# A change to a kernel

A Trainium2 kernel in Tile. Each change is traced through the code before it is run; then its result is given, and at the end why.

## The inputs

From the reference program:

~~~python
D_MODEL = 1024
BATCH = 1
SEQ = 512
DEPTH = 1
EPS = 1e-6
D_MIX = D_MODEL
HG_HEADS = 4
HG_DK = 128
HG_DV = 128
HG_WIDTH = HG_HEADS * HG_DV
HG_CHUNK = 64
NSA_HEADS = 8
NSA_KV_GROUPS = 2
NSA_HD = 64
NSA_WIDTH = NSA_HEADS * NSA_HD
NSA_KV = NSA_KV_GROUPS * NSA_HD
CMP_BLOCK = 32
CMP_STRIDE = 16
CMP_HIDDEN = 256
SEL_BLOCK = 64
N_SEL = 16
WINDOW = 512
Q_BLOCK = 128
ROPE_THETA = 10000.0
N_EXPERTS = 64
TOP_K = 8
N_GROUPS = 8
TOPK_GROUPS = 4
EXPERT_HIDDEN = 256
SHARED_HIDDEN = 256
ROUTED_SCALE = 2.5
EXPERT_BLOCK = 128
IN_SPLITS = (HG_WIDTH,) * 4 + (NSA_WIDTH,) + (NSA_KV,) * 6 + (3 * NSA_HEADS,)
IN_COLS = 4 * HG_WIDTH + NSA_WIDTH + 6 * NSA_KV + 3 * NSA_HEADS
DEPTH_2 = 2
HEAD_DIM = 64
N_Q_HEADS = 8
N_KV_HEADS = 2
ATTN_WIDTH = N_Q_HEADS * HEAD_DIM
KV_WIDTH = N_KV_HEADS * HEAD_DIM
LRU_HEADS = 4
LRU_WIDTH = LRU_HEADS * HEAD_DIM
CONV_GROUPS = 4
CONV_WIDTH = CONV_GROUPS * HEAD_DIM
MIX_WIDTH = ATTN_WIDTH + LRU_WIDTH + CONV_WIDTH
WINDOW_2 = 128
def setup_inputs(seed=0):
    out = dict(first_inputs(seed))
    for name, value in second_inputs(seed + 1).items():
        if name != "x":
            out[name + "_2"] = value
    return out
def setup_inputs(seed=0):
    import zlib
    import numpy as np
    out = dict(_drawn_inputs(seed))
    spreads = {}
    factors = {'norm1_g': 2.745,
     'hg_norm_g': 5.719,
     'cmp_pos_k': 8.0,
     'cmp_b1_k': 44.363,
     'cmp_b1_v': 43.662,
     'attn_sinks_2': 3.595,
     'lru_gate_a_b_2': 25.472,
     'lru_gate_x_b_2': 8.0,
     'g_final_2': 8.108,
     'cmp_pos_v': 6.705,
     'norm2_g': 3.924}
    for name, (base, spread) in spreads.items():
        noise = np.random.default_rng([zlib.crc32(name.encode()), seed]).standard_normal(out[name].shape)
        drawn = base * np.exp(spread * noise) if base else spread * noise
        out[name] = __import__('jax').numpy.asarray(drawn.astype(out[name].dtype))
    for name, factor in factors.items():
        out[name] = (out[name] * factor).astype(out[name].dtype)
    return out
~~~

## The kernel

This version passes the check below. Parts that the changes do not touch are left out, as marked.

~~~python
from contextlib import nullcontext
import numpy as np
import concourse.bass as bass
import concourse.tile as tile
from concourse import mybir
F32 = mybir.dt.float32
F32R = mybir.dt.float32r
BF = mybir.dt.bfloat16
I32 = mybir.dt.int32
U8 = mybir.dt.uint8
U32 = mybir.dt.uint32
AF = mybir.ActivationFunctionType
OP = mybir.AluOpType
AX = mybir.AxisListType
S = 512
D = 1024
KT = 8
EPS = 1e-6
# ... lines 19 to 24 stand in the diff
         [80] * 6 + [76] * 4 + [72] * 3 + [68] * 5 + [64] * 2 + [60] * 4 + [56] * 4 + [52] * 3 + [48] * 2 +
         [44] * 2 + [40] * 3 + [36] * 2 + [28])
HEAVY = 14
_MID = list(range(FIRST + HEAVY, NE - 1))
RANK = (list(range(FIRST)) + [_MID[i // 2] if i % 2 == 0 else _MID[-1 - i // 2] for i in range(len(_MID))]
        + list(range(FIRST, FIRST + HEAVY)) + [NE - 1])
CAP = [SLOTS[r] for r in RANK]
def const_arrays():
    half = 32
    inv = (10000.0 ** (-np.arange(half, dtype=np.float64) / half)).astype(np.float32)
    ang = (np.arange(S, dtype=np.float32)[None, :] * inv[:, None]).astype(np.float32).astype(np.float64)
    cos, sin = np.cos(ang).astype(np.float32), np.sin(ang).astype(np.float32)
# ... lines 37 to 69 left out
    cpk = np.zeros((128, 270), np.float32)
    cpk[:, 206:270] = np.array(RANK)[None, :]
    cpk[:, 0:128] = np.arange(128)[None, :]
    g = np.arange(8)
    cpk[:, 128:192] = (g[None, :] < g[:, None]).astype(np.float32).reshape(1, 64)
# ... lines 75 to 78 left out
    cpk[:, 192:204] = ids.reshape(128, 12)
    cpk[:, 204] = 512.0 + np.arange(128)
    cpk[:, 205] = -cpk[:, 204]
    cst["cpk"] = cpk
    cst["cap"] = np.broadcast_to(np.array(CAP, np.float32)[None], (128, NE)).copy()
    e = np.arange(NE)
    key = (NE - 1 - e + np.where(e < FIRST, (FIRST - e) << 20, 0)).astype(np.float32)
    kc = np.zeros((NE, NE + 2), np.float32)
    kc[:, :NE] = key[None]
    kc[:, NE] = key
    kc[:, NE + 1] = e
    cst["key"] = kc
    return cst
VEC = {}
def vec_layout(inputs):
    cols, off = [], 0
    def add(name, a):
# ... lines 96 to 99 left out
        cols.append(a)
# ... lines 101 to 120 left out
class Kern:
    def __init__(self, tc, p, dbg=None, stop=None):
        self.tc, self.nc, self.p, self.dbg, self.stop = tc, tc.nc, p, dbg or {}, stop
    def vec(self, name, i=0, n=1):
        o, _ = VEC[name]
        return self.vecs[:, o + i:o + i + n]
    def bank(self, tag):
        return self.ps.tile([128, 512], F32, name="ps_" + tag, tag=tag, bufs=self.banks[tag])
    def after(self, ins):
        return self.tc.issue_after(ins.ins) if ins is not None else nullcontext()
    def mm3(self, ps, ah, al, bh, bl, first, last):
        mm = self.nc.tensor.matmul
        mm(ps, ah, bh, start=first, stop=False)
        mm(ps, ah, bl, start=False, stop=False)
        return mm(ps, al, bh, start=False, stop=last)
    def split(self, src, hi, lo, eng=None):
        self.copied = self.nc.scalar.copy(hi, src)
        self.rest = self.nc.vector.tensor_tensor(lo, src, hi.bitcast(F32), OP.subtract)
    def raw(self):
        return self.wp.tile([128, 2048], F32, name="wraw", tag="wraw", bufs=3)
    def whl(self):
        return (self.wp.tile([128, 1024], F32R, name="whi", tag="whi"),
                self.wp.tile([128, 1024], F32R, name="wlo", tag="wlo"))
# ... lines 144 to 146 left out
    def mod_acc(self, src, cact, col0):
        nc = self.nc
        acc = self.m4.tile([128, 1024], F32, name="macc", tag="macc", bufs=3)
        for k in range(8):
            if self.mslots is not None and self.mcount % 6 < 4:
                w = self.mslots[:, self.mcount % 6]
            else:
                w = self.m4.tile([128, 1024], F32, name="mraw", tag="mraw", bufs=2)
# ... lines 155 to 165 left out
        ps = self.bank(tag)
# ... lines 167 to 174 left out
    def setup(self):
        nc, p, cp = self.nc, self.p, self.cp
        self.vecs = cp.tile([128, p["vec"].shape[1]], F32, name="vecs")
        nc.sync.dma_start(self.vecs, p["vec"])
        self.ident = cp.tile([128, 128], F32, name="ident")
        nc.sync.dma_start(self.ident, p["ident"])
        self.ones = cp.tile([128, 128], F32, name="ones")
        nc.vector.memset(self.ones, 1.0)
        self.eps = cp.tile([128, 1], F32, name="eps")
        nc.vector.memset(self.eps, EPS)
        self.identb = cp.tile([128, 128], BF, name="identb")
        nc.vector.tensor_copy(self.identb, self.ident)
        self.cpk = cp.tile([128, 334], F32, name="cpk")
        self.cact = cp.tile([128, 8], F32, name="cact")
        nc.scalar.activation(self.cact, self.vec("c", 0, 8), AF.Silu)
        self.cact2 = cp.tile([128, 8], F32, name="cact2")
        nc.scalar.activation(self.cact2, self.vec("c_2", 0, 8), AF.Silu)
    def rstd_cols(self, ss, out, first=None):
        nc = self.nc
        with self.after(first):
            sq = nc.scalar.activation(out, ss, AF.Sqrt, bias=self.eps, scale=1.0 / D)
        nc.vector.reciprocal(out, out)
        return sq
    def phase_a(self):
        nc, p, bp = self.nc, self.p, self.bp
        self.w0 = self.load_w(p["w_in"][0], 512, 256)
        xt = self.ap_.tile([128, 4, D], F32, name="xt", tag="tok")
# ... lines 202 to 204 left out
        xT = [self.big.tile([128, 4, S], F32, name="xT0", tag="big") for _ in range(2)]
        acc = self.ppl.tile([128, 2, D], F32, name="acc0", tag="pp")
        for n in range(2):
            for k in range(8):
# ... lines 209 to 211 left out
                w = w2[:, k % 2 * D:k % 2 * D + D]
                self.hold = nc.sync.dma_start(w, p["w_ada"][0, k * 128:(k + 1) * 128, (1 - n) * D:(2 - n) * D])
# ... lines 214 to 218 left out
        ss = bp.tile([128, 4], F32, name="ss1")
        junk = self.ppl.tile([128, 2048], F32, name="junk", tag="pp")
        for i in range(4):
            nc.scalar.activation(junk[:, 0:D], xt[:, i], AF.Square, accum_out=ss[:, i:i + 1])
        rstd = bp.tile([128, 4], F32, name="rstd1")
        self.rstd_cols(ss, rstd)
# ... lines 225 to 239 left out
        self.hh = self.hp.tile([128, KT, S], F32R, name="hh", tag="hh")
        self.hl = self.hp.tile([128, KT, S], F32R, name="hl", tag="hl")
        bs = self.bank("sc")
        self.ps0 = [self.bank("pj") for _ in range(2)]
        for k in range(KT):
# ... lines 245 to 248 left out
            nc.scalar.activation(self.hh[:, k], h, AF.Identity, bias=b)
            nc.vector.scalar_tensor_tensor(self.hl[:, k], h, b, self.hh[:, k].bitcast(F32), op0=OP.add,
                                           op1=OP.subtract)
        for k in range(KT):
            wh, wl = self.wk(self.w0, k)
            for a in range(2):
                c = slice(a * 128, (a + 1) * 128)
                self.mm3(self.ps0[a], wh[:, c], wl[:, c], self.hh[:, k], self.hl[:, k], k == 0, k == KT - 1)
# ... lines 257 to 263 left out
    def split_w(self, wv, n):
        out = []
        for a in range(2):
            hi, lo = self.whl()
            hv = hi[:, :4 * n].rearrange("p (k c) -> p k c", k=4)
            lv = lo[:, :4 * n].rearrange("p (k c) -> p k c", k=4)
            self.split(wv[:, 4 * a:4 * a + 4], hv, lv)
            out.append((hv, lv))
# ... lines 272 to 275 left out
    def fm(self, w, c0, n=128):
        ps = self.bank(self.pj)
        for k in range(KT):
            h, l = self.wk(w, k)
            self.mm3(ps[0:n, :], h[:, c0:c0 + n], l[:, c0:c0 + n], self.hh[:, k], self.hl[:, k], k == 0, k == KT - 1)
        return ps
    def tm(self, w, c0, n, ps, i):
        for k in range(KT):
            h, l = self.wk(w, k)
            t = slice(i * 128, (i + 1) * 128)
            self.mm3(ps, self.hh[:, k, t], self.hl[:, k, t], h[:, c0:c0 + n], l[:, c0:c0 + n], k == 0, k == KT - 1)
# ... lines 287 to 302 left out
    def b_consts(self):
# ... lines 304 to 318 left out
        nc.sync.dma_start(self.cpk[:, 0:270], p["cpk"])
        nc.sync.dma_start(self.cpk[:, 270:334], p["router_bias"][0:1, :].to_broadcast([128, 64]))
# ... lines 321 to 326 left out
        ps = self.bank("pj")
        nc.tensor.matmul(ps, self.rot, src, start=True, stop=True)
# ... lines 329 to 332 left out
    def b_mods(self):
        yield from self.mod_sub(0, 0)
        cols, rows = [], []
        for n in (3, 4, 2, 5):
            for v in self.mod_acc(self.p["w_ada"][0], self.cact, n * D):
                if v is None:
                    yield
            if n in (3, 4):
                t = self.cp.tile([128, 8], F32, name=f"mc{n}")
                self.mod_cols(v, t, self.vec("b_ada", n * 8, 8), "sc")
                cols.append(t)
            else:
                self.row_bc(v, n * D, "sc")
                rows.append(v)
# ... lines 347 to 351 left out
    def kv_proj(self, win):
# ... lines 353 to 361 left out
        for b in range(2):
            ps = self.fm(w, b * 128)
# ... lines 364 to 367 left out
            self.kr.append(k_)
# ... lines 369 to 371 left out
        for i2 in range(2):
            ps = self.bank("pj")
            for ii in range(2):
                self.tm(w, 0, 256, ps[:, ii * 256:(ii + 1) * 256], 2 * i2 + ii)
            nc.scalar.copy(self.vt[:, 2 * i2:2 * i2 + 2], ps[:].rearrange("p (i b c) -> p i b c", i=2, b=2))
            yield
    def gates_proj(self, win):
        nc, mid = self.nc, self.mid
        w = self.load_w(win, 3328, 24)
        ps = self.fm(w, 0, 24)
# ... lines 382 to 384 left out
        ps = self.bank("tr")
# ... lines 386 to 389 left out
    def tok_proj(self, win, dst, c0, fn):
        for c in range(2):
            w = self.load_w(win, c0 + 256 * c, 256)
            for i2 in range(2):
                ps = self.bank("pj")
                for ii in range(2):
                    self.tm(w, 0, 256, ps[:, ii * 256:(ii + 1) * 256], 2 * i2 + ii)
# ... lines 397 to 399 left out
    def phase_b(self):
# ... lines 401 to 405 left out
        for _ in self.hg_levels():
# ... lines 407 to 415 left out
        for n, _ in enumerate(fills()):
# ... lines 417 to 423 left out
        for c in range(2):
# ... lines 425 to 431 left out
            for tt in range(2):
                t = 2 * c + tt
                ps = self.fm(w, tt * 128)
# ... lines 435 to 448 left out
        for _ in hgt:
# ... lines 450 to 454 left out
        oh = [big.tile(F4, F32R, name="oh", tag="big") for _ in range(2)]
# ... lines 456 to 468 left out
        self.hh = self.hp.tile([128, KT, S], F32R, name="h2h", tag="hh")
        self.hl = self.hp.tile([128, KT, S], F32R, name="h2l", tag="hl")
        junk = bp.tile([128, D], F32, name="junk", tag="vt")
# ... lines 472 to 479 left out
        for h in range(2):
            for c in range(4):
                w = self.load_w(p["w_out"][0], 256 * c, 256)
                cs = slice(256 * c, 256 * (c + 1))
# ... lines 484 to 495 left out
            if h:
# ... lines 497 to 500 left out
                self.sha = [self.shared_up(0, ("sc", "sc"), "pv", [mid.tile([128, 512], F32, name="ssa", tag="pt", bufs=3)
                                                                   for _ in range(2)])]
            ss = bp.tile([128, 2], F32, name="ss2", tag="ss2", bufs=2)
            for ii in range(2):
                nc.scalar.activation(junk, self.x1[:, 2 * h + ii], AF.Square, accum_out=ss[:, ii:ii + 1])
            self.rstd_cols(ss, ss)
            h2 = self.ppl.tile([128, 2, D], F32, name="h2", tag="pp")
            for ii in range(2):
                nc.vector.tensor_scalar(h2[:, ii], self.x1[:, 2 * h + ii], ss[:, ii:ii + 1], None, op0=OP.mult)
            hs = slice(h * 256, (h + 1) * 256)
            for k in range(0, KT, 2):
                ps = self.bank("tr")
                for kk in range(2):
                    for ii in range(2):
                        c0 = (2 * kk + ii) * 128
                        nc.tensor.transpose(ps[:, c0:c0 + 128], h2[:, ii, (k + kk) * 128:(k + kk + 1) * 128], self.ident)
                t2 = mid.tile([128, 512], F32, name="h2t", tag=("kraw", "pct")[k // 2 % 2], bufs=1)
                for kk in range(2):
# ... lines 519 to 525 left out
                    self.split(t, self.hh[:, k + kk, hs], self.hl[:, k + kk, hs])
                pb = self.bank("pj" if h else "sc")
                for ii in range(2):
                    for kk in range(2):
                        c0 = (2 * ii + kk) * 128
                        nc.tensor.transpose(pb[:, c0:c0 + 128], t2[:, kk * 256 + ii * 128:kk * 256 + ii * 128 + 128],
                                            self.ident)
                nc.scalar.copy(h2[:, :, k * 128:(k + 2) * 128], pb[:].rearrange("p (i c) -> p i c", i=2))
            if h:
# ... lines 535 to 537 left out
                self.lgT = self.m4.tile([128, S], F32, name="lgT", tag="mraw", bufs=2)[0:64]
                nc.scalar.copy(self.lgT, psr[0:64, :])
            for ii in range(2):
                i = 2 * h + ii
                nc.gpsimd.dma_start(self.h2d[i * 128:(i + 1) * 128, :], h2[:, ii])
        self.dump("x1", self.x1[:])
    def compress(self, win):
# ... lines 545 to 548 left out
        for n, nm in enumerate("kv"):
            ps = self.fm(w, n * 128)
            raw = mid.tile([128, S], F32, name="kcraw", tag="kraw", bufs=1)
            nc.scalar.copy(raw, ps)
            R = self.m4.tile([128, 16, 2, 32], F32, name="R", tag="macc", bufs=3)
# ... lines 554 to 566 left out
        for nm in "kv":
            R = Rs[nm]
            w1 = [self.raw() for _ in range(2)]
# ... lines 570 to 573 left out
            pss = [self.bank("sc") for _ in range(2)]
# ... lines 575 to 608 left out
    def hg_inputs(self, win):
# ... lines 610 to 614 left out
        for c in range(2):
            if c:
                w = self.load_w(win, 768, 256)
            for a in range(2):
                h = 2 * c + a
                ps = self.fm(w, a * 128) if c else self.ps0[a]
# ... lines 621 to 626 left out
        for c in range(2):
            w = self.load_w(win, 256 * c, 256)
            for a in range(2):
                ps = self.fm(w, a * 128)
                nc.scalar.mul(QP[:, 2 * c + a], ps, 128.0 ** -0.5)
    def hg_levels(self):
# ... lines 633 to 639 left out
        def diag_level(li):
            for h in range(4):
                ps = self.bank("tr")
                for i in range(4):
                    t_ = slice(i * 128, (i + 1) * 128)
# ... lines 645 to 652 left out
        for li in range(1, 10):
# ... lines 654 to 679 left out
            for h in range(4):
                th = tv[:, h * hb:(h + 1) * hb]
                qv = QP[:, h].rearrange("p (n two m) -> p n two m", two=2, m=m)
                kv = KS[:, h].rearrange("p (n two m) -> p n two m", two=2, m=m)
                if m == 1:
                    nc.vector.tensor_tensor(qv[:, :, 1, 0], qv[:, :, 1, 0], th[:, :, 0], OP.mult)
                    nc.vector.tensor_tensor(kv[:, :, 0, 0], kv[:, :, 0, 0], th[:, :, 1], OP.mult)
                else:
                    nc.vector.tensor_tensor(qv[:, :, 1], qv[:, :, 1], th[:, :, 0:1].to_broadcast([128, hb, m]), OP.mult)
                    nc.vector.tensor_tensor(kv[:, :, 0], kv[:, :, 0], th[:, :, 1:2].to_broadcast([128, hb, m]), OP.mult)
# ... lines 690 to 702 left out
    def hg_pv(self):
        nc, bp, mid, AO, vh = self.nc, self.bp, self.mid, self.AO, self.vh
        self.hss = bp.tile([128, 4, 4], F32, name="hss")
        for i in range(4):
# ... lines 707 to 712 left out
            for h in range(4):
                junk = mid.tile([128, 128], F32, name="junkh", tag="hdn", bufs=2)
                nc.scalar.activation(junk, self.ohg[:, i, h * 128:(h + 1) * 128], AF.Square, accum_out=self.hss[:, i, h:h + 1])
    def hg_norm(self, Gt):
        nc, p = self.nc, self.p
        ss = self.hss
        ng = self.mid.tile([128, 512], F32, name="ng", tag="kraw", bufs=1)
        nc.gpsimd.dma_start(ng, p["hg_norm_g"][0:1, :].to_broadcast([128, 512]))
        nc.scalar.activation(ss, ss, AF.Sqrt, bias=self.eps, scale=1.0 / 128)
        nc.vector.reciprocal(ss, ss)
        for i in range(4):
            ov = self.ohg[:, i].rearrange("p (h e) -> p h e", h=4)
            nc.vector.tensor_tensor(ov, ov, ss[:, i, :, None].to_broadcast([128, 4, 128]), OP.mult)
            nc.vector.tensor_tensor(Gt[:, i], Gt[:, i], ng, OP.mult)
            nc.vector.tensor_tensor(self.ohg[:, i], self.ohg[:, i], Gt[:, i], OP.mult)
    def nsa_cmp(self, i, qn):
        nc, mid, bp = self.nc, self.mid, self.bp
        t_ = slice(i * 128, (i + 1) * 128)
# ... lines 731 to 757 left out
    def nsa_att(self, i, g, pct, qr):
        nc, mid, bp = self.nc, self.mid, self.bp
        t_ = slice(i * 128, (i + 1) * 128)
        nk = (i + 1) * 128
        gp = slice(g * 64, (g + 1) * 64)
# ... lines 763 to 767 left out
        for b in range(2):
# ... lines 769 to 772 left out
            for t in range(4):
# ... lines 774 to 777 left out
                nc.scalar.activation(pp[:, t, 0:nk], ps[:, 0:nk], AF.Exp, bias=mx[:, t:t + 1], scale=-1.0,
                                     accum_out=sm[:, t:t + 1])
# ... lines 780 to 797 left out
    def row_bc(self, acc, col0, tag):
        nc = self.nc
        b = self.m4.tile([128, D], F32, name="brow", tag="mraw", bufs=2)
        nc.gpsimd.dma_start(b, self.p["b_ada"][0:1, col0:col0 + 1024].to_broadcast([128, 1024]))
        for a in range(2):
            cs = slice(a * 512, (a + 1) * 512)
            ps = self.bank(tag)
            nc.tensor.matmul(ps, self.ones, acc[:, cs], start=True, stop=True)
            nc.vector.tensor_tensor(acc[:, cs], ps, b[:, cs], OP.add)
    def load_gu(self, gu, n=0, first=None):
        nc = self.nc
        if len(gu.shape) == 3:
            gv = gu.rearrange("o k c -> (o k) c").rearrange("(p k) c -> p k c", p=128)
        else:
            gv = gu.rearrange("(k p) c -> p k c", p=128)
        if n % 4 == 0:
            pieces = []
            for a in range(2):
                w = self.raw() if a or first is None else first
                nc.sync.dma_start(w[:].rearrange("p (k c) -> p k c", k=4), gv[:, 4 * a:4 * a + 4])
                pieces += [w[:, 0:1024], w[:, 1024:2048]]
            return pieces
        tag = ("hh", "hl", "tok")[n % 4 - 1]
        w = (self.ap_ if tag == "tok" else self.hp).tile([128, 4096], F32, name="wbig", tag=tag)
        for a in range(2):
            nc.sync.dma_start(w[:, a * 2048:(a + 1) * 2048].rearrange("p (k c) -> p k c", k=4), gv[:, 4 * a:4 * a + 4])
        return [w[:, b * 1024:(b + 1) * 1024] for b in range(4)]
    def load_dn(self, dn, n=0):
        if len(dn.shape) == 3:
            dv = dn.rearrange("o k c -> (o k) c").rearrange("(p k) c -> p k c", p=128)
        else:
            dv = dn.rearrange("(k p) c -> p k c", p=128)
        w = self.raw() if n % 4 == 0 else self.cpool.tile([128, 2048], F32, name="dnraw", tag="dnraw", bufs=DNRAW)
        self.loaded = self.nc.sync.dma_start(w[:].rearrange("p (k c) -> p k c", k=2), dv)
        return w
    def gu_piece(self, raws, n):
        hi, lo = self.whl()
        self.split(raws[n], hi, lo)
        v = "p (k c) -> p k c"
        return hi[:].rearrange(v, k=2), lo[:].rearrange(v, k=2)
    def dn_piece(self, raws, half):
        hi, lo = self.whl()
        v = "p (k c) -> p k c"
        hv, lv = hi[:].rearrange(v, k=2), lo[:].rearrange(v, k=2)
        src = raws[:].rearrange(v, k=2)[:, :, half * 512:(half + 1) * 512]
# ... lines 843 to 847 left out
    def expert_act(self, ps, scale, m, split=None):
        nc, c = self.nc, self.cpool
        s = c.tile([128, 256], F32, name="es", tag="es", bufs=2)[0:m]
        self.silu = nc.scalar.activation(s, ps[0:m, 0:256], AF.Silu)
        a = c.tile([128, 256], F32, name="ea", tag="ea", bufs=2)[0:m]
        self.last = nc.vector.scalar_tensor_tensor(a, s, scale[0:m], ps[0:m, 256:512], op0=OP.mult, op1=OP.mult)
        pst = self.bank("at")
        with self.after(self.mark2):
            for k in range(2):
                nc.tensor.transpose(pst[:, k * 128:k * 128 + m], a[:, k:256:2], self.ident[0:m, 0:m])
        src = pst[:, 0:256].rearrange("p (k t) -> p k t", k=2)[:, :, 0:m]
        if not split:
            af = c.tile([128, 2, 128], F32, name="eaf", tag="eaf", bufs=2)
            self.turned = self.turned[1:] + [nc.scalar.copy(af[:, :, 0:m], src)]
            return af, None, None
        ah = c.tile([128, 2, 128], F32R, name="eah", tag="eaf", bufs=2)
        al = c.tile([128, 2, 128], F32R, name="eal", tag=split)
        self.split(src, ah[:, :, 0:m], al[:, :, 0:m])
        self.turned = self.turned[1:] + [self.copied]
        return None, ah, al
    def shared_up(self, h, banks, tbank, tmp, first=None):
        nc = self.nc
        pss = [self.bank(t) for t in banks]
        for n in range(4):
            with self.tc.issue_after(first) if first is not None and n == 3 else nullcontext():
                gh, gl = self.gu_piece(self.shg, n)
            for ii in range(2):
                t = slice((2 * h + ii) * 128, (2 * h + ii + 1) * 128)
                for j in range(2):
                    k = 2 * n + j
                    self.mm3(pss[ii], self.hh[:, k, t], self.hl[:, k, t], gh[:, j], gl[:, j], k == 0, k == KT - 1)
        ahl = self.m4.tile([128, 2, 2, 2, 128], F32R, name="sha", tag="mraw", bufs=2)
        for ii in range(2):
            s, a = tmp[ii][:, 0:256], tmp[ii][:, 256:512]
            nc.scalar.activation(s, pss[ii][:, 0:256], AF.Silu)
            nc.vector.tensor_tensor(a, s, pss[ii][:, 256:512], OP.mult)
# ... lines 884 to 886 left out
            self.split(pst[:, 0:256].rearrange("p (k t) -> p k t", k=2), ahl[:, 0, ii], ahl[:, 1, ii])
        return ahl
    def shared_down(self):
# ... lines 890 to 892 left out
        ys = [self.m4.tile([128, D], F32, name="sy", tag="macc", bufs=3) if i % 2 else
              c.tile([128, D], F32, name="sy", tag="ey", bufs=2) for i in range(4)]
        for half in range(2):
            cs = slice(half * 512, (half + 1) * 512)
            dh, dl = self.dn_piece(self.shd, half)
            for i in range(4):
                ahl = self.sha[i // 2]
                ps = self.bank("dn")
                for k in range(2):
                    self.mm3(ps, ahl[:, 0, i % 2, k], ahl[:, 1, i % 2, k], dh[:, k], dl[:, k], k == 0, k == 1)
                nc.vector.tensor_tensor(ys[i][:, cs], ps, self.g2[:, cs], OP.mult)
                if half:
                    nc.gpsimd.dma_start(self.accd[1][i * 128:(i + 1) * 128, :], ys[i])
    def phase_c(self):
        nc, p, c = self.nc, self.p, self.cpool
        hh, hl = self.hh, self.hl
        accd = [self.dp.tile([S, D], F32, name=f"acc{n}d") for n in range(2)]
        self.mark = self.mark2 = self.mark3 = None
        self.onesb = c.tile([128, 128], BF, name="onesb")
        self.tri = c.tile([128, 128], BF, name="tri")
        self.iob = c.tile([128, 128], BF, name="iob")
        iof, glow, bias = self.cpk[:, 0:128], self.cpk[:, 128:192].rearrange("p (a b) -> p a b", a=8), self.cpk[:, 270:334]
        self.ids = self.cpk[:, 192:204].rearrange("p (i n) -> p i n", i=4)
        self.dmy = self.cpk[:, 204:206]
        nc.vector.memset(self.onesb, 1.0)
        nc.vector.tensor_scalar(self.tri, iof, self.ids[:, 0, 0:1], None, op0=OP.is_gt)
        nc.vector.tensor_copy(self.iob, iof)
        key = c.tile([NE, NE + 2], F32, name="key")
        nc.sync.dma_start(key, p["key"])
# ... lines 922 to 928 stand in the diff
            self.ring.append(r)
        psl = self.bank("tr")
        for i in range(4):
            nc.tensor.transpose(psl[:, i * 64:(i + 1) * 64], self.lgT[:, i * 128:(i + 1) * 128], self.ident[0:64, 0:64])
        E4 = [128, 4, 64]
        def t4(name, dt=F32):
            return c.tile(E4, dt, name=name, tag=name)
        def f(t_):
            return t_[:].rearrange("p i e -> p (i e)")
        sco = t4("sco")
        sig = nc.scalar.activation(f(sco), psl[:, 0:256], AF.Sigmoid)
        cho = t4("cho")
# ... lines 941 to 951 left out
        nc.vector.tensor_tensor(ce, other, own, OP.is_equal)
# ... lines 953 to 970 left out
        nc.vector.tensor_scalar(f(sel), f(sel), -3e38, None, op0=OP.is_equal)
# ... lines 972 to 980 left out
        self.widx = c.tile([128, NE], F32, name="widx")
        self.iidx = c.tile([128, NE], I32, name="iidx")
# ... lines 983 to 986 left out
        self.sha.append(self.shared_up(1, ("gu", "gu"), "gu", [c.tile([128, 512], F32, name="ssa", tag="th", bufs=2)
                                                               for _ in range(2)], sig.ins))
# ... lines 989 to 991 left out
        for j in range(4):
            nc.tensor.matmul(cps[0:NE, 0:64], self.onesb[:, 0:NE], selb[:, j], start=j == 0, stop=j == 3)
        cpc = self.bank("at")
        for j in range(4):
            nc.tensor.matmul(cpc[0:NE, 0:1], selb[:, j], self.onesb[:, 0:1], start=j == 0, stop=j == 3)
        ccol = c.tile([NE, 2], F32, name="ccol")
        nc.vector.tensor_copy(ccol[:, 0:1], cpc[0:NE, 0:1])
        nc.vector.scalar_tensor_tensor(ccol[:, 1:2], ccol[:, 0:1], 64.0, key[:, NE:NE + 1], op0=OP.mult, op1=OP.add)
        rank = c.tile([NE, NE + 1], F32, name="rank")
        nc.vector.scalar_tensor_tensor(rank[:, 0:NE], cps[0:NE, 0:64], 64.0, key[:, 0:NE], op0=OP.mult, op1=OP.add)
        nc.vector.tensor_scalar(rank[:, 0:NE], rank[:, 0:NE], ccol[:, 1:2], None, op0=OP.is_gt)
        nc.vector.tensor_reduce(rank[:, NE:NE + 1], rank[:, 0:NE], AX.X, OP.add)
        perm = c.tile([NE, NE], F32, name="perm")
        nc.vector.tensor_scalar(perm, self.cpk[0:NE, 206:270], rank[:, NE:NE + 1], None, op0=OP.is_equal)
        for src in (sel, wt):
            pst = self.bank("tr")
            for i in range(4):
                nc.tensor.transpose(pst[0:NE, i * 128:(i + 1) * 128], src[:, i], self.ident)
            sT = c.tile([NE, S], F32, name="sT", tag="tl", bufs=2)
            nc.scalar.copy(sT, pst[0:NE, :])
            pso = self.bank("dn")
# ... lines 1013 to 1016 left out
        self.pos, self.RH = self.positions(sel, selb, NE), self.columns(wt, cho, NE)
# ... lines 1018 to 1020 left out
        nc.tensor.matmul(cpp[0:1, 0:64], key[:, NE + 1:NE + 2], perm, start=True, stop=True)
        nc.tensor.matmul(cpp[0:1, 64:128], ccol[:, 0:1], perm, start=True, stop=True)
        self.order = c.tile([1, NE], I32, name="order")
# ... lines 1024 to 1031 left out
        for n in range(NE):
            if n % 2 == 0 and n + 6 < NE:
                with self.after(self.last):
                    self.slots(n + 6, 2, self.pos, self.RH)
            e = slice(n, n + 1) if n < FIRST else bass.ds(self.order_at(self.order[0:1, n:n + 1]), 1)
            gu = self.load_gu(p["w_exp_gu"][0, e], n)
            dns.append(self.load_dn(p["w_exp_dn"][0, e], n))
            pg = self.routed_up(self.ring[n % 4], gu, CAP[n])
            if n + 4 < NE:
                self.gather(n + 4)
            if pend is not None:
                self.routed_down(*pend[1], dns[n - 1], self.iidx[:, n - 1:n], CAP[n - 1], n - 1)
            pend = e, self.expert_act(pg, self.widx[:, n:n + 1], CAP[n], {NE - 2: "sco", NE - 1: "mk"}.get(n))
        self.routed_down(*pend[1], dns[NE - 1], self.iidx[:, NE - 1:NE], CAP[NE - 1], NE - 1)
        self.fin = self.raw()[:, 0:D]
        with self.after(self.loaded):
            nc.sync.dma_start(self.fin, p["final_g"][None, :].to_broadcast([128, D]))
        self.pre = []
        for c0, ins in zip((0, 2816), self.turned):
# ... lines 1051 to 1056 stand in the diff
                                   skip_runtime_bounds_check_because="the order is a permutation of the experts")
    def gather(self, n):
        self.gather_rows(self.ring[n % 4], self.iidx[:, n:n + 1], CAP[n])
    def gather_rows(self, g, i_ap, cap):
        self.nc.gpsimd.indirect_dma_start(out=g[0:cap], out_offset=None, in_=self.h2d[:],
                                          in_offset=bass.IndirectOffsetOnAxis(ap=i_ap[0:cap], axis=0),
                                          bounds_check=S - 1, oob_is_err=False)
    def positions(self, sel, selb, n):
        nc, c = self.nc, self.cpool
        ps = self.bank("sl")
        for i in range(4):
            for j in range(i + 1):
# ... lines 1069 to 1087 left out
    def slots(self, e0, n, pos, RH):
        ps = self.bank("sl")
        for e in range(e0, e0 + n):
            self.slot_sums(ps[:, (e - e0) * 6:(e - e0) * 6 + 6], pos[:, :, e], RH[:, :, e])
        self.slot_lists(ps, n, self.widx[:, e0:e0 + n], self.iidx[:, e0:e0 + n])
    def slot_sums(self, ps, pos, rh):
        nc = self.nc
        for i in range(4):
            oh = self.cpool.tile([128, 128], BF, name="oh1", tag="oh1", bufs=4)
            nc.vector.tensor_scalar(oh, self.iob, pos[:, i:i + 1], None, op0=OP.is_equal)
            nc.tensor.matmul(ps, oh, rh[:, i], start=i == 0, stop=i == 3)
    def slot_lists(self, ps, n, widx, iidx):
# ... lines 1100 to 1109 left out
        nc.vector.tensor_tensor(iidx, t[:, :, 2], u, OP.add)
    def overflow(self):
        nc, c, p, tc = self.nc, self.cpool, self.p, self.tc
        most = nc.values_load(self.cnt[0:1, 64:65], min_val=0, max_val=S)
        with tc.If(most > 0):
            with tc.For_i(0, NE, 1) as n:
                n_e = nc.values_load(self.cnt[0:1, bass.ds(n, 1)], min_val=0, max_val=S)
                with tc.If(n_e > 0):
                    e = bass.ds(self.order_at(self.order[0:1, bass.ds(n, 1)]), 1)
                    pos = c.tile([128, 4], F32, name="ovp", tag="ovp")
                    nc.vector.tensor_copy(pos, self.pos[:, :, bass.ds(n, 1)].rearrange("p i o -> p (i o)"))
                    rh = c.tile([128, 4, 6], BF, name="ovr", tag="ovr")
                    nc.vector.tensor_copy(rh, self.RH[:, :, bass.ds(n, 1), :].rearrange("p i o n -> p (i o) n"))
                    cap = c.tile([128, 1], F32, name="ovc", tag="ovc")
                    nc.vector.tensor_copy(cap, self.cap[:, bass.ds(n, 1)])
                    nc.vector.tensor_scalar(pos, pos, cap, None, op0=OP.subtract)
                    for r in range(-(-(S - min(CAP)) // 128)):
                        if r:
                            nc.vector.tensor_scalar(pos, pos, -128.0, None, op0=OP.add)
                        ps = self.bank("sl")
                        self.slot_sums(ps[:, 0:6], pos, rh)
                        wi = c.tile([128, 1], F32, name="ovw", tag="ovw")
# ... lines 1132 to 1141 stand in the diff
        tl = c.tile([128, KT, 128], F32R, name="tl", tag="tl", bufs=2)
        for a in range(2):
            ps = self.bank("tr")
            for k in range(4):
                with self.after(self.mark):
                    nc.tensor.transpose(ps[:, k * 128:k * 128 + m], g[0:m, 4 * a + k:D:8], self.ident[0:m, 0:m])
            pv = ps[:].rearrange("p (k t) -> p k t", k=4)[:, :, 0:m]
            self.split(pv, th[:, 4 * a:4 * a + 4, 0:m], tl[:, 4 * a:4 * a + 4, 0:m])
        pg = self.bank("gu")
        for n in range(4):
            gh, gl = self.gu_piece(gu, n)
            self.mark3 = self.copied
            for j in range(2):
                k = 2 * n + j
                mm = self.mm3(pg[0:m], th[:, k, 0:m], tl[:, k, 0:m], gh[:, j], gl[:, j], k == 0, k == KT - 1)
                if k == 2:
                    self.mark = mm
# ... lines 1159 to 1168 stand in the diff
            ps = self.bank("dn")
            if af is None:
                dh, dl = self.dn_piece(dn, half)
                for k in range(2):
                    self.mark2 = self.mm3(ps[0:m], ah[:, k, 0:m], al[:, k, 0:m], dh[:, k], dl[:, k], k == 0, k == 1)
            else:
# ... lines 1175 to 1189 stand in the diff
        hh = self.hp.tile([128, KT, S], F32R, name="dhh", tag="hh")
        hl = self.hp.tile([128, KT, S], F32R, name="dhl", tag="hl")
        w = d.tile([128, 1], F32, name="sqw", tag="sqw", bufs=1)
        seq = [nc.scalar.sqrt(w, self.eps)]
        st = [d.tile([128, 6], F32, name="ss3", tag="ss3", bufs=2) for _ in range(2)]
# ... lines 1195 to 1206 stand in the diff
                for kk in range(2):
                    for i in range(2):
                        c0 = (2 * kk + i) * 128
                        nc.tensor.transpose(ps[:, c0:c0 + 128], area[:, 2 * h + i, (k + kk) * 128:(k + kk + 1) * 128],
                                            self.ident)
                with self.after(seq[-1] if h == 0 else None):
                    cp = nc.scalar.copy(self.xT[:, k:k + 2, h * 256:(h + 1) * 256], ps[:].rearrange("p (k s) -> p k s", k=2))
            if h == 0:
                seq.append(cp)
        def first(h):
            r, q, rq = (st[h][:, 2 * j:2 * j + 2] for j in range(3))
            seq.append(self.rstd_cols(r, r, seq[-1]))
            nc.vector.tensor_tensor(rq, r, r, OP.mult)
            nc.vector.tensor_tensor(q, q, rq, OP.mult)
        def second(h):
            r, q, rq = (st[h][:, 2 * j:2 * j + 2] for j in range(3))
            seq.append(self.rstd_cols(q, q, seq[-1]))
# ... lines 1224 to 1233 left out
        with self.tc.high_priority():
# ... lines 1235 to 1242 left out
            self.norm_half(0, A, B, b0[:, 0:256], hh, hl)
# ... lines 1244 to 1246 left out
            self.norm_half(1, A, B, b1[:, 0:256], hh, hl)
        for h, ps in enumerate((b0, b1)):
            t = self.th("sq", "sq", 3)
# ... lines 1250 to 1255 left out
        self.hh, self.hl = hh, hl
        self.first = 3
    def mod_sub(self, l, s):
        nc, cp = self.nc, self.cp
        src = self.p["w_mod_2"][l]
        res = []
        for n in range(3):
            col0 = (3 * s + n) * D
            acc = None
            for v in self.mod_acc(src, self.cact2, col0):
                acc = v
                if v is None:
                    yield
            t = cp.tile([128, 8], F32, name="modc", tag="modc", bufs=12)
            self.mod_cols(acc, t, self.vec("b_mod", l * 72 + (3 * s + n) * 8, 8), self.mt)
            res.append(t)
# ... lines 1272 to 1281 left out
    def tick(self):
        if self.mg is not None:
# ... lines 1284 to 1288 left out
    def t2(self, name):
        return self.dpool.tile([128, S], F32, name=name, tag="t2", bufs=4)
    def th(self, name, tag, n):
        return self.dpool.tile([128, 256], F32, name=name, tag=tag, bufs=n)
    def new_stats(self):
        self.ssp = []
    def sq_add(self, k, h):
        nc = self.nc
        x = self.xT[:, k, h * 256:(h + 1) * 256]
        t = self.th("sq", "sq", 3)
        nc.scalar.square(t, x)
        if k == 0:
            self.ssq = t
            w = self.dpool.tile([128, 1], F32, name="sqw", tag="sqw", bufs=1)
# ... lines 1303 to 1305 left out
        else:
            self.ssp.append(self.bank("sm"))
# ... lines 1308 to 1311 left out
    def rstd_bank(self, h):
        nc, d = self.nc, self.dpool
        r = d.tile([128, 2], F32, name="rs", tag="rs", bufs=2)
        self.rstd_cols(self.ssp[h][:, 0:2], r)
        ps = self.bank("sm")
# ... lines 1317 to 1320 left out
    def norm_h(self, A, B):
        nc = self.nc
        hh = self.hp.tile([128, KT, S], F32R, name="dhh", tag="hh")
        hl = self.hp.tile([128, KT, S], F32R, name="dhl", tag="hl")
        for h in range(2):
            if h:
                self.rs.append(self.rstd_bank(1))
            self.norm_half(h, A, B, self.rs[h], hh, hl)
        self.hh, self.hl = hh, hl
        self.first = 3
    def norm_half(self, h, A, B, rs, hh, hl):
        nc, hs = self.nc, slice(h * 256, (h + 1) * 256)
        for k in range(KT):
            t = self.th("hn", "hn", 3)
            a, b = A[:, k:k + 1], B[:, k:k + 1]
            nc.vector.scalar_tensor_tensor(t, self.xT[:, k, hs], a, rs, op0=OP.mult, op1=OP.mult)
            nc.scalar.activation(hh[:, k, hs], t, AF.Identity, bias=b)
            self.hold = nc.vector.scalar_tensor_tensor(hl[:, k, hs], t, b, hh[:, k, hs].bitcast(F32), op0=OP.add,
                                                       op1=OP.subtract)
    def fmh(self, w, c0):
        if self.first <= 0:
            return self.fm(w, c0)
        self.first -= 1
        ps = self.bank("fm")
        for h in range(2):
            hs = slice(h * 256, (h + 1) * 256)
            for k in range(KT):
                wh, wl = self.wk(w, k)
                self.mm3(ps[:, hs], wh[:, c0:c0 + 128], wl[:, c0:c0 + 128], self.hh[:, k, hs], self.hl[:, k, hs],
                         k == 0, k == KT - 1)
        return ps
    def ffn(self, gu, dn, G, late):
        nc, d = self.nc, self.dpool
        f0 = 0
        ah, al = self.ah, self.al
        for gi, nf in enumerate((8, 8, 6)):
            n = 0
            for pr in range(nf // 2):
                c0 = (f0 + 2 * pr) * 128
                if self.pre is not None:
                    wg, wu = (self.split_w(w, 256) for w in self.pre)
                    self.pre = None
                else:
                    wg = self.load_w(gu, c0, 256)
                    wu = self.load_w(gu, 2816 + c0, 256)
                for j in range(2):
# ... lines 1367 to 1371 left out
                    self.split(s, ah[:, n], al[:, n])
# ... lines 1373 to 1377 left out
            self.down(dn, f0, list(range(nf)), G, gi == 2)
            f0 += nf
    def down(self, dn, f0, order, G, last):
# ... lines 1381 to 1384 left out
        for h in range(2 if last else 1):
            N = 256 if last else S
            hs = slice(h * 256, h * 256 + N)
            for dp in range(4):
                w = self.raw()
                wv = w[:, :nf * 256].rearrange("p (k c) -> p k c", k=nf)
                nc.sync.dma_start(wv, dn[f0 * 128:(f0 + nf) * 128].rearrange("(k p) c -> p k c", p=128)[:, :, dp * 256:(dp + 1) * 256])
                ps = [self.bank("dn")[:, 0:N], self.bank("dn")[:, 0:N]]
                for b in range(2):
                    k0, k1 = 4 * b, min(4 * b + 4, nf)
                    hi, lo = self.whl()
                    n = k1 - k0
                    hv = hi[:, :n * 256].rearrange("p (k c) -> p k c", k=n)
                    lv = lo[:, :n * 256].rearrange("p (k c) -> p k c", k=n)
                    self.split(wv[:, k0:k1], hv, lv)
                    for j in range(2):
                        cs = slice(j * 128, (j + 1) * 128)
                        for n in range(k0, k1):
                            k = order[n]
                            self.mm3(ps[j], hv[:, k - k0, cs], lv[:, k - k0, cs], ah[:, k, hs], al[:, k, hs],
# ... lines 1405 to 1414 left out
    def d_setup(self):
        nc, p, d = self.nc, self.p, self.cp
# ... lines 1417 to 1440 left out
    def mixer(self, l, G):
        nc, p, d = self.nc, self.p, self.dpool
        win = p["w_in_2"][l]
        wv2 = win.rearrange("(k p) c -> p k c", p=128)
        area = self.ap_.tile([128, 4096], F32, name="mxa", tag="tok")
        q = area[:, 0:2048].rearrange("p (t s) -> p t s", t=4)
        v = area[:, 2048:2560].rearrange("p (i c) -> p i c", i=4)
        kk = self.m4.tile([128, 1024], F32, name="kk", tag="mraw", bufs=2)[:, 0:S]
        swab = self.m4.tile([128, 1024], F32, name="swab", tag="mraw", bufs=2)[:].bitcast(BF).rearrange(
# ... lines 1450 to 1471 left out
        for ps in proj2(768):
# ... lines 1473 to 1475 left out
            lxps.append(t)
        for ps in proj2(1024):
            t = mx("gl")
            nc.scalar.activation(t[:, 0:S], ps, AF.Gelu_apprx_tanh)
            gls.append(t)
        lru = []
        for c in range(2):
            lxp = lxps[c]
            if c == 0:
                lc, na, ig = (area[:, 2560 + 512 * n:3072 + 512 * n] for n in range(3))
# ... lines 1486 to 1491 left out
            lru.append((lc, na, ig))
        w = self.load_w(win, 512, 256)
        ps = self.fmh(w, 0)
        nc.scalar.copy(kk, ps)
        for c in range(2):
            lc, na, ig = lru[c]
            for n, (dst, bn) in enumerate(((na, "ga_b"), (ig, "gx_b"))):
                ps = self.bank("fm")
# ... lines 1500 to 1502 left out
        nc.scalar.copy(vf, self.fm(w, 128))
        ps = self.bank("sm")
# ... lines 1505 to 1507 left out
        for c in range(2):
# ... lines 1509 to 1515 left out
            for tt in range(2):
                nc.scalar.copy(q[:, 2 * c + tt], self.fm(w, tt * 128))
        for c in range(2):
# ... lines 1519 to 1532 left out
            self.split(gl, ah[:, 4 + c], al[:, 4 + c])
# ... lines 1534 to 1536 left out
        for ps in proj2(1536):
# ... lines 1538 to 1540 left out
            scps.append(t)
        for c, ps in enumerate(proj2(1792)):
            nc.vector.tensor_tensor(scps[c][:, 2:514], scps[c][:, 2:514], ps, OP.mult)
        for c, ps in enumerate(proj2(1280)):
# ... lines 1545 to 1550 left out
            self.split(sc, ah[:, 6 + c], al[:, 6 + c])
        self.down(p["w_out_2"][l], 0, [0, 1, 2, 3, 6, 7, 4, 5], G, True)
    def swa(self, l, i, q, kk, v, swab):
        nc, d = self.nc, self.dpool
        t_ = slice(i * 128, (i + 1) * 128)
# ... lines 1556 to 1559 left out
        pp = [self.m4.tile([128, 4, 256], F32, name="swp", tag="macc", bufs=3) for _ in range(2)]
        for h in range(0, 8, 2):
            ps = self.bank("dn")[:, 0:2 * nk].rearrange("p (t k) -> p t k", t=2)
            g = h // 4
            gp = slice(g * 64, (g + 1) * 64)
# ... lines 1565 to 1571 left out
            for a in range(2):
                nc.scalar.activation(pp[g][:, (h + a) % 4, 0:nk], ps[:, a], AF.Exp, bias=nm[:, h + a:h + a + 1],
                                     scale=0.125, accum_out=sm[:, h + a:h + a + 1])
# ... lines 1575 to 1579 left out
        for g in range(2):
            gp = slice(g * 64, (g + 1) * 64)
# ... lines 1582 to 1588 left out
            for j in range(nj):
# ... lines 1590 to 1594 left out
                pts.append(pt)
# ... lines 1596 to 1599 left out
        self.split(pso[:].rearrange("p (k s) -> p k s", k=4), self.ah[:, 0:4, t_], self.al[:, 0:4, t_])
    def phase_d(self):
# ... lines 1602 to 1605 left out
        self.ah = self.dpool.tile([128, KT, S], F32R, name="ah")
        self.al = self.dpool.tile([128, KT, S], F32R, name="al")
        for l in range(2):
            for s in range(3):
# ... lines 1610 to 1613 left out
                self.mslots = self.ap_.tile([128, 4, D], F32, name="mw", tag="tok") if todo else None
# ... lines 1615 to 1621 left out
                while self.mg is not None:
# ... lines 1623 to 1626 left out
        for h in range(2):
            rs = self.rstd_bank(h) if h else self.rs[0]
            ys = []
# ... lines 1630 to 1646 left out
def body(tc, p, dbg=None, stop=None):
    K = Kern(tc, p, dbg, stop)
    PS = bass.MemoryType.PSUM
    with tc.tile_pool(name="cst", bufs=1) as K.cp, \
            tc.tile_pool(name="wts", bufs=3) as K.wp, \
            tc.tile_pool(name="hT", bufs=1) as K.hp, \
            tc.tile_pool(name="tok", bufs=1) as K.ap_, \
            tc.tile_pool(name="m4", bufs=2) as K.m4, \
# ... lines 1655 to 1674 left out
        with tc.tile_pool(name="psd", bufs=1, space=PS, reuse_waits="tile") as K.ps, \
                tc.tile_pool(name="dpool", bufs=1, reuse_waits="tile") as K.dpool:
# ... lines 1677 to 1700 left out
~~~

## The check

Each version is built for the chip and then run in the instruction-level simulator with its race detector on. The run must end, and the outputs must be finite and agree with the reference within bounds. A version can fail by a data race, a semaphore race, a deadlock, NaN or inf, wrong values, a read of memory that it has not written, or a refusal by the build. The simulator fills memory that was never written with NaN and refuses most reads of bytes that still belong to an earlier tile. Tile gives a tile its slot at its first write; tiles of one tag take their slots in the order in which the code first writes them, while other ready work may be reordered; a deadlock over slots is found when the kernel is built.

## Change 1, to the kernel above

~~~diff
--- before.py
+++ after.py
@@ -19,6 +19,7 @@
 NEG = -1e30
 DNRAW = 3
 MXB = 7
+KEEP = 2
 NE = 64
 FIRST = 3
 SLOTS = [128] * FIRST + ([128] * 3 + [120] + [112] + [108] + [104] + [100] * 2 + [96] * 2 + [92] * 2 + [88] * 4 + [84] * 3 +
@@ -922,7 +923,7 @@
         self.cap = c.tile([128, NE], F32, name="cap")
         nc.sync.dma_start(self.cap, p["cap"])
         self.accd = accd
-        self.ring = []
+        self.ring, self.kept = [], []
         for n in range(4):
             r = c.tile([128, D], F32, name=f"ring{n}", tag="ring", bufs=4)
             nc.vector.memset(r, 0.0)
@@ -1051,6 +1052,8 @@
             with self.after(ins):
                 self.pre.append(self.load_raw(p["w_ffn1_gu_2"][0], c0, 256, nc.scalar))
         self.mark = self.mark2 = self.mark3 = None
+        self.idf = self.cp.tile([128, KEEP], F32, name="idf")
+        nc.vector.tensor_copy(self.idf, self.iidx[:, NE - KEEP:NE])
         self.overflow()
     def order_at(self, ap):
         return self.nc.values_load(ap, [mybir.EngineType.SP], min_val=0, max_val=NE - 1,
@@ -1132,10 +1135,10 @@
                         ii = c.tile([128, 1], I32, name="ovi", tag="ovi")
                         self.slot_lists(ps, 1, wi, ii)
                         self.mark = self.mark2 = self.mark3 = None
-                        gu, dn = self.load_gu(p["w_exp_gu"][0, e], 1), self.load_dn(p["w_exp_dn"][0, e], 1)
+                        gu, dn = self.load_gu(p["w_exp_gu"][0, e], 2), self.load_dn(p["w_exp_dn"][0, e], 1)
                         g = self.ring[0]
                         self.gather_rows(g, ii, 128)
-                        self.routed_down(*self.expert_act(self.routed_up(g, gu, 128), wi, 128), dn, ii, 128, r)
+                        self.routed_down(*self.expert_act(self.routed_up(g, gu, 128), wi, 128), dn, ii, 128, 0)
     def routed_up(self, g, gu, m):
         nc, c = self.nc, self.cpool
         th = c.tile([128, KT, 128], F32R, name="th", tag="th", bufs=2)
@@ -1159,10 +1162,10 @@
         return pg
     def routed_down(self, af, ah, al, dn, i_ap, m, n):
         nc, c = self.nc, self.cpool
-        if af is not None and n % 2:
+        if af is not None and n % 2 and n < NE - 1:
             y = self.m4.tile([128, D], F32, name="ey", tag="macc", bufs=3)
         else:
-            y = c.tile([128, D], F32, name="ey", tag="ey" if af is not None else "th", bufs=2)
+            y = c.tile([128, D], F32, name="ey", tag="ey", bufs=2)
         dv = dn[:].rearrange("p (k c) -> p k c", k=2)
         for half in range(2):
             cs = slice(half * 512, (half + 1) * 512)
@@ -1175,15 +1178,39 @@
                 for k in range(2):
                     self.mark2 = nc.tensor.matmul(ps[0:m], af[:, k, 0:m], dv[:, k, cs], start=k == 0, stop=k == 1)
             nc.vector.tensor_tensor(y[0:m, cs], ps[0:m], self.g2[0:m, cs], OP.mult)
+        if n >= NE - KEEP:
+            tag, bufs = ("macc", 3) if n == NE - 1 else ("mraw", 2)
+            hi, lo = (self.m4.tile([128, D], F32R, name="kept", tag=tag, bufs=bufs) for _ in range(2))
+            self.split(y[0:m], hi[0:m], lo[0:m])
+            self.kept.append((hi, lo))
+            return
         nc.gpsimd.indirect_dma_start(out=self.accd[n % 2][:], in_=y[0:m], in_offset=None, compute_op=OP.add,
                                      out_offset=bass.IndirectOffsetOnAxis(ap=i_ap[0:m], axis=0),
                                      bounds_check=S - 1, oob_is_err=False)
+    def add_kept(self, i):
+        nc = self.nc
+        oh = self.dpool.tile([128, KEEP, 128], F32R, name="oz", tag="hn", bufs=3)
+        for n in range(KEEP):
+            m = CAP[NE - KEEP + n]
+            nc.vector.tensor_scalar(oh[0:m, n], self.cpk[0:m, 0:128], 128.0 * i, self.idf[0:m, n:n + 1], op0=OP.add,
+                                    op1=OP.is_equal)
+        y = self.ys[i]
+        nc.vector.tensor_tensor(y, y, self.zs[:, i], OP.add)
+        for half in range(2):
+            cs = slice(half * 512, (half + 1) * 512)
+            ps = self.bank(("dn", "fm")[i % 2])
+            for n in range(KEEP):
+                m = CAP[NE - KEEP + n]
+                for w in range(2):
+                    nc.tensor.matmul(ps, oh[0:m, n], self.kept[n][w][0:m, cs], start=n + w == 0,
+                                     stop=n == KEEP - 1 and w == 1)
+            nc.vector.tensor_tensor(y[:, cs], y[:, cs], ps, OP.add)
     def moe_end(self, A, B):
         nc, p, d = self.nc, self.p, self.dpool
         area, fg = self.ap_.tile([128, 4, D], F32, name="fin", tag="tok"), self.fin
-        ys = [self.m4.tile([128, D], F32, name="mo", tag=t, bufs=b) for t, b in (("macc", 3),) * 2 + (("mraw", 2),) * 2]
+        ys = self.ys = [area[:, i] for i in range(4)]
         self.xT = d.tile([128, KT, S], F32, name="xT")
-        zs = self.hp.tile([128, 4, D], F32, name="mo2", tag="hh")
+        zs = self.zs = self.hp.tile([128, 4, D], F32, name="mo2", tag="hh")
         for i in range(4):
             for dst, src in ((ys[i], self.accd[0]), (zs[:, i], self.accd[1])):
                 nc.sync.dma_start(dst, src[i * 128:(i + 1) * 128, :])
@@ -1195,12 +1222,12 @@
         def sums(n):
             y, z, i, ss = ys[n], area[:, n], n % 2, st[n // 2]
             junk = hl[:, 2 * n:2 * n + 2].rearrange("p k s -> p (k s)")
-            nc.vector.tensor_tensor(y, y, zs[:, n], OP.add)
+            self.add_kept(n)
             with self.after(seq[-1]):
                 seq.append(nc.scalar.activation(junk, y, AF.Square, accum_out=ss[:, i:i + 1]))
             nc.vector.tensor_tensor(z, y, fg, OP.mult)
             with self.after(seq[-1]):
-                seq.append(nc.scalar.activation(y, z, AF.Square, accum_out=ss[:, 2 + i:3 + i]))
+                seq.append(nc.scalar.activation(junk, z, AF.Square, accum_out=ss[:, 2 + i:3 + i]))
         def turned(h):
             for k in range(0, KT, 2):
                 ps = self.bank("fm" if h == 0 else "dn")
~~~

### Trace

1. The hunks in order.
- `KEEP = 2`: experts n = 62 and 63 are kept on chip.
- `self.kept = []`: a list only.
- End of `phase_c`: new `idf` [128, 2] F32 in pool `cp`, copied from `iidx[:, 62:64]`.
- `overflow`: `load_gu(..., 2)` moves the big weight tile from tag "hh" to "hl"; `routed_down` gets n = 0 for r.
- `routed_down`: `y` selection changes, tag "th" becomes "ey"; for n >= 62, `hi`, `lo` F32R in `m4` ("mraw" bufs 2 or "macc" bufs 3), no scatter.
- `add_kept`: `oh` [128, 2, 128] F32R, tag "hn" bufs 3; PSUM tags "dn", "fm"; four matmuls per half.
- `moe_end`: `ys` becomes views of `area` ("tok"); `zs` is stored on `self`.
- `sums`: the add moves into `add_kept`; the second Square writes `junk`.

2. Sizes. `RANK` ends with `range(3, 17)` and then 63. So RANK[62] = 16 and RANK[63] = 63. SLOTS by index: 0-5 are 128, 6 is 120, 7 is 112, 8 is 108, 9 is 104, 10-11 are 100, 12-13 are 96, 14-15 are 92, 16-19 are 88. CAP[62] = 88, CAP[63] = 28.

3. `idf`. Is `iidx[:, 62:64]` written first? `slots(n + 6, 2, ...)` runs for even n with n + 6 < 64; n = 56 covers columns 62 and 63. `slot_lists` writes `iidx` through `tensor_tensor(iidx, t[:, :, 2], u, OP.add)` over the slice `self.iidx[:, e0:e0 + n]`, all 128 partitions. The int32 to fp32 conversion on VectorE is exact below 2^24, and the values are token ids or the dummy `512 + partition`. `cp` is opened outermost in `body`, so `idf` survives into `moe_end`.

4. The `y` tile. Experts 62 and 63 get `split` = "sco" and "mk", so `af` is None and both take the else branch, tag "ey" bufs 2. The users of "ey" are n = 60 (released by its scatter), 62 and 63. Each of the last two is released once `split` has read it. `y[0:m, cs]` is written for both halves before `split(y[0:m], ...)` reads rows 0:m.

5. "mraw" slots (2). n = 62 takes both, written inside the loop at n = 63. Who held them? `self.sha` has two `ahl` tiles of tag "mraw", read by `shared_down`; `lgT` is read at the top of `phase_c`. The call of `shared_down` is left out. Its tags ("dn", "ey", `self.cpool`) and its plain write of `accd[1]`, which must precede the odd experts' accumulating scatters, place it before the expert loop. Both slots are then free. The kept pair lives until `add_kept(3)`. Between the two points, does any "mraw" tile get written? `overflow` reaches `routed_up`, `expert_act`, `routed_down` with n = 0: tags "th", "tl", "whi", "wlo", "es", "ea", "eaf", "ey", "hl", "dnraw". None is "mraw". The former "mraw" users in `moe_end`, `ys[2]` and `ys[3]`, are gone.

6. "macc" slots (3). Odd n up to 61 use "macc" for `y`, each freed by its scatter. n = 63 takes two slots for `hi`, `lo`. `b_mods` appends `mod_acc` results for n = 2 and 5 to `rows`; how `self.g2` is stored is left out. If `g2` holds one "macc" slot, the count is g2 + hi + lo = 3, which fits. With n = 0 `overflow` no longer asks for "macc", since `n % 2` is 0, so no fourth request arises inside the loop. `hi` of n = 63 may wait on the scatter of 61 or 59, and those need nothing from 63.

7. `overflow` tags. `n % 4 - 1` = 1 selects "hl", pool `hp` bufs 1. Its last holder is `wbig` of n = 62 (62 % 4 = 2), released after `routed_up(62)`. `dhl` is allocated later in `moe_end`. All rounds now accumulate into `accd[0]`; Tile orders those DMAs on the same DRAM tile. The sum `accd[0] + accd[1]` is unchanged. Overflow rows of experts 62 and 63 are scattered, as n = 0 is below 62.

8. `area`. Tag "tok", bufs 1, last held by `wbig` of n = 63 (63 % 4 = 3). Its first write is now the DMA `dma_start(ys[i], accd[0][...])`, which waits for `routed_up(63)` and for the scatters into `accd[0]`; both precede it without depending on it. Aliasing: `y` and `z` are both `area[:, n]`. Order in `sums`: `add_kept` completes `y`; the first Square reads `y` into `junk`; `tensor_tensor(z, y, fg, OP.mult)` works in place on the identical range, ordered after the Square by Tile; the second Square reads `z` and writes `junk`. Had it still written `y`, `turned` would transpose squares; the changed line prevents that. `junk` is [128, 1024], equal to `z`.

9. `oh`. `oh[p, n, c] = (c + 128*i == idf[p, n])`, with `cpk[:, 0:128]` = arange(128). For i = 0 tokens 0-127, for i = 3 tokens 384-511. A dummy id of 512 or more matches nothing. Input and pointer scalar both start at partition 0. The tile is 1024 bytes per partition, equal to `th("hn", "hn", 3)` at [128, 256] F32, and bufs agree. A VectorE write of an F32R tile already appears in `split` for `lo`. Rows 0:88 and 0:28 are written and only these are read.

10. Matmuls. lhsT `oh[0:m, n]` is [m, 128], rhs `kept[n][w][0:m, cs]` is [m, 512], both F32R, output [128, 512], one bank. `start` is true only at n = w = 0; `stop` only at n = 1, w = 1. All four write all 128 partitions, so the written-bits set by the first make the rest accumulate. One-hot times hi plus lo rebuilds `y`. Could a dummy row carry NaN into the sum through a zero weight? The ring tiles are `memset` to 0 and later hold finite rows of `h2d`, so dummy rows are finite. The group mixes K = 88 and K = 28. The Trainium skill, PSUM — Partial Sum Buffer, warns that different row tiles must not write one bank together; both operands here start at partition 0, so they share row group 0 and are not separate row tiles.

11. Banks. `moe_end` already uses "fm" and "dn" in `turned`. Each `ps` is released by `tensor_tensor(y[:, cs], y[:, cs], ps, OP.add)`, one PSUM input only. The allocation of `b0`, `b1` and the call order of `sums` and `turned` are left out. `kept` sits in `m4`, which outlives `cpool`.

12. "hn" order. Four `oh` tiles rotate through three slots with the `norm_half` tiles; each `oh` is freed by its own matmuls, which need only `kept` and a bank.

13. Weighing. No printed line gives a certain fault. The riskiest new access is the kept pair in "macc" held across `overflow`, closed by the change of `r` to `0` in the `routed_down` call, with the aliasing of `y` and `z` closed by the Square into `junk`. A slot deadlock from an unseen holder remains possible only. The forecast is a pass.

Verdict before the run: it passes the check (chance of passing: 69 in 100).

### Result

The version passed the check. It also gave the right result on a Trainium2 chip.

## Why change 1 passed

A near version deadlocked:

~~~text
DeadlockException: Deadlock detected!
Tile wraw_12179 (needed by I-12180, InstDMACopy from kernel.py::263) is waiting for a slot of tag 'wraw' (without tag= or offset=, a tile's tag is its name) of pool 'wts' (bufs=3); all of that tag's slots are held by wraw_11230, wraw_11232, wraw_11234.
Tile whi_11338 (needed by I-11252, BassTileConditionalBlock from kernel.py::1117) is waiting for a slot of tag 'whi' (without tag= or offset=, a tile's tag is its name) of pool 'wts' (bufs=3); only 2 of that tag's slots are held (by whi_11186, whi_11226), but this control-flow block can't start until as many are free as its body uses.
[cut]
~~~

From that version to this one:

~~~diff
--- before.py
+++ after.py
@@ -1163,8 +1163,8 @@
     def routed_down(self, af, ah, al, dn, i_ap, m, n):
         nc, c = self.nc, self.cpool
-        if af is not None and n % 2:
+        if af is not None and n % 2 and n < NE - 1:
             y = self.m4.tile([128, D], F32, name="ey", tag="macc", bufs=3)
         else:
-            y = c.tile([128, D], F32, name="ey", tag="ey" if af is not None else "th", bufs=2)
+            y = c.tile([128, D], F32, name="ey", tag="ey", bufs=2)
         dv = dn[:].rearrange("p (k c) -> p k c", k=2)
         for half in range(2):
@@ -1180,5 +1180,6 @@
             nc.vector.tensor_tensor(y[0:m, cs], ps[0:m], self.g2[0:m, cs], OP.mult)
         if n >= NE - KEEP:
-            hi, lo = self.whl()
+            tag, bufs = ("macc", 3) if n == NE - 1 else ("mraw", 2)
+            hi, lo = (self.m4.tile([128, D], F32R, name="kept", tag=tag, bufs=bufs) for _ in range(2))
             self.split(y[0:m], hi[0:m], lo[0:m])
             self.kept.append((hi, lo))
@@ -1208,6 +1209,5 @@
         nc, p, d = self.nc, self.p, self.dpool
         area, fg = self.ap_.tile([128, 4, D], F32, name="fin", tag="tok"), self.fin
-        ys = self.ys = [self.m4.tile([128, D], F32, name="mo", tag=t, bufs=b)
-                        for t, b in (("mraw", 2),) * 2 + (("macc", 3),) * 2]
+        ys = self.ys = [area[:, i] for i in range(4)]
         self.xT = d.tile([128, KT, S], F32, name="xT")
         zs = self.zs = self.hp.tile([128, 4, D], F32, name="mo2", tag="hh")
@@ -1228,5 +1228,5 @@
             nc.vector.tensor_tensor(z, y, fg, OP.mult)
             with self.after(seq[-1]):
-                seq.append(nc.scalar.activation(y, z, AF.Square, accum_out=ss[:, 2 + i:3 + i]))
+                seq.append(nc.scalar.activation(junk, z, AF.Square, accum_out=ss[:, 2 + i:3 + i]))
         def turned(h):
             for k in range(0, KT, 2):
~~~

The easiest place to break is the lifetime of the kept pairs. They are written in `routed_down` for n = 62 and 63 and last read in `add_kept(3)`, so they stay live across `self.overflow()`.

The deciding rule comes from the message. As the message puts it for tag "whi", this control-flow block can't start until as many slots are free as its body uses.

The near version kept the pairs with `hi, lo = self.whl()`. That held 2 of the 3 "whi" slots, likely as whi_11186 and whi_11226. The block's body calls `gu_piece`, which calls `whl()`, so I-11252 waited for slots that only `add_kept`, traced after the block, releases. The "wraw" wait is likely a consequence: the holders are likely `self.fin` and the two `self.pre` tiles, which are read after the block.

`whl()` also stands in the passing kernel. There the weight pieces from `gu_piece` and `dn_piece` are released by their `mm3` calls before the block.

The line that keeps it right is `tag, bufs = ("macc", 3) if n == NE - 1 else ("mraw", 2)`. With n = 0 the printed body asks for neither tag. `ys = self.ys = [area[:, i] ...]` removes the four "mo" tiles from those tags. Left there, they would likely wait on the kept pairs (not run).

The trace in hindsight. Steps 5 and 6 decided it: they set tags that `overflow` requests against those of the kept pairs. The list in step 5 leaves out "oh1", "slt", "slu", the "ov" tags and the PSUM tags, none of which is "mraw" or "macc".

Step 4 is false in "The users of "ey" are n = 60 ..., 62 and 63". All 32 even n use it, as do n = 63, two `sy` tiles and the `overflow` rounds. The outcome is unaffected.

Steps resting on left-out lines or a guess: 3 (the values in `iidx`), 5 (where `shared_down` is called), 6 (where `g2` lives), 11 (the bank order, and `m4` outliving `cpool`). The pass shows that none of these hid a fault that the check sees, and it settles the "unseen holder" doubt of step 13. The right result on the chip settles, for these inputs, the mixed K = 88 and K = 28 group of step 10.

To carry over. When a change keeps a tile alive across a `tc.If` or `For_i` block, list every tag that the block's body allocates, helpers included. The kept tile is safest in a tag outside that list, or where as many of the tag's slots stay free as the body uses, and no tile needed before its last read may wait for its slot.
